# A change to a kernel

A Trainium2 kernel in raw Bass. Each change is traced through the code before it is run; then its result is given, and at the end why.

## The inputs

From the reference program:

~~~python
D_MODEL = 1024
BATCH = 1
SEQ = 1024
DEPTH = 1
D_MIX = D_MODEL
A_HEADS = 8
A_HEAD_DIM = 64
D_A = A_HEADS * A_HEAD_DIM
B_GROUPS = 8
B_GROUP_DIM = 64
D_B = B_GROUPS * B_GROUP_DIM
D_IN = 2 * D_A + D_B
CHUNK = 128
N_EXPERTS = 64
TOP_K = 8
N_EXPERT_GROUPS = 8
TOPK_GROUPS = 4
D_EXPERT = 256
D_SHARED = 256
ROUTED_SCALE = 2.5
EXPERT_BLOCK = 128
EPS = 1e-6
kernel_name = "hybrid_sgu_fnet_moe_encoder"
_drawn_inputs = setup_inputs
def setup_inputs(seed: int = 0) -> dict:
    key = jax.random.key(seed)
    ks = jax.random.split(key, 22)
    f32 = jnp.float32
    L = DEPTH
    def nrm(k, shape, scale):
        return jax.random.normal(k, shape, f32) * scale
    return {
        "x": jax.random.normal(ks[0], (BATCH, SEQ, D_MODEL), f32),
        "norm1_g": 1.0 + nrm(ks[1], (L, D_MODEL), 0.01),
        "w_in": nrm(ks[2], (L, D_MODEL, D_IN), D_MODEL ** -0.5),
        "sgu_ln_g": 1.0 + nrm(ks[3], (L, D_A), 0.01),
        "sgu_ln_b": nrm(ks[4], (L, D_A), 0.02),
        "w_spatial": nrm(ks[5], (L, A_HEADS, CHUNK, CHUNK), CHUNK ** -0.5),
        "b_spatial": 1.0 + nrm(ks[6], (L, A_HEADS, CHUNK), 0.01),
        "out_norm_a_g": 1.0 + nrm(ks[7], (L, D_A), 0.01),
        "out_norm_b_g": 1.0 + nrm(ks[8], (L, D_B), 0.01),
        "w_out": nrm(ks[9], (L, D_MIX, D_MODEL), D_MIX ** -0.5),
        "norm2_g": 1.0 + nrm(ks[10], (L, D_MODEL), 0.01),
        "w_router": nrm(ks[11], (L, D_MODEL, N_EXPERTS), D_MODEL ** -0.5),
        "router_bias": nrm(ks[12], (L, N_EXPERTS), 0.01),
        "w_gate": nrm(ks[13], (L, N_EXPERTS, D_MODEL, D_EXPERT), D_MODEL ** -0.5),
        "w_up": nrm(ks[14], (L, N_EXPERTS, D_MODEL, D_EXPERT), D_MODEL ** -0.5),
        "w_down": nrm(ks[15], (L, N_EXPERTS, D_EXPERT, D_MODEL), D_EXPERT ** -0.5),
        "ws_gate": nrm(ks[16], (L, D_MODEL, D_SHARED), D_MODEL ** -0.5),
        "ws_up": nrm(ks[17], (L, D_MODEL, D_SHARED), D_MODEL ** -0.5),
        "ws_down": nrm(ks[18], (L, D_SHARED, D_MODEL), D_SHARED ** -0.5),
        "final_norm_g": 1.0 + nrm(ks[19], (D_MODEL,), 0.01),
    }
def setup_inputs(seed=0):
    import zlib
    import numpy as np
    out = dict(_drawn_inputs(seed))
    spreads = {}
    factors = {}
    for name, (base, spread) in spreads.items():
        noise = np.random.default_rng([zlib.crc32(name.encode()), seed]).standard_normal(out[name].shape)
        drawn = base * np.exp(spread * noise) if base else spread * noise
        out[name] = __import__('jax').numpy.asarray(drawn.astype(out[name].dtype))
    for name, factor in factors.items():
        out[name] = (out[name] * factor).astype(out[name].dtype)
    return out
~~~

## The kernel

This version passes the check below. Parts that the changes do not touch are left out, as marked.

~~~python
from contextlib import ExitStack
import concourse.bass as bass
from concourse import mybir
P = 128
D = 1024
S = 1024
NC = S // P
KD = D // P
DA = 512
NH = 8
HD = DA // NH
NE = 64
# ... lines 13 to 22 left out
TAB = NITEM + 8
# ... lines 24 to 38 left out
R8 = 0.5 ** 0.5
HALF = NC // 2
# ... lines 41 to 44 left out
def build(nc, x, g1, w_in, ln_g, ln_b, wsT, bsT, ga, gb, w_out, g2, w_router, rbias, wg, wu, wd,
          sg, su, sd, dft_pos, dft_ch, gf, out, hn_d, y_d):
    ctx = ExitStack()
    with ctx:
        top = [nc.sbuf_base]
        def place(name, shape, dt, at=None):
            size = 2 if dt in (BF16, F16) else 4
            n = size
            for s in shape[1:]:
                n *= s
            n = (n + 31) // 32 * 32
            if at is None:
                at = top[0]
                top[0] += n
            return nc.alloc_sbuf_tensor_at(name, shape, dt, offset=at)
        base0 = top[0] = (top[0] + 63) // 64 * 64
        KB = 1024
        X_AT = base0
        T_AT = X_AT + 32 * KB
        W_AT = T_AT + 32 * KB
        U_AT = W_AT + 48 * KB
        V_AT = U_AT + 16 * KB
        Z_AT = V_AT + 16 * KB
        S_AT = Z_AT + 16 * KB
        D_AT = S_AT + 8 * KB
        R_AT = D_AT + 8 * KB
# ... lines 71 to 79 stand in the diff
        w_out_sb = place("w_out_sb", [P, KD, D], F32, W_AT)
        w_out_high = [place("w_out_high0", [P, 4, D], F32R, U_AT), place("w_out_high1", [P, 4, D], F32R, Z_AT)]
# ... lines 82 to 88 stand in the diff
        sd_high = place("sd_high", [P, KF, D], F32R, X_AT + 16 * KB)
        hq_high = place("hq_high", [P, 3, KF, P], F32R, X_AT + 24 * KB)
        hq_rest = place("hq_rest", [P, 3, KF, P], F32R, X_AT + 28 * KB)
        xq_high = place("xq_high", [P, 2, KD, P], F32R, Z_AT)
# ... lines 93 to 109 stand in the diff
        gb_row = place("gb_row", [P, DA], F32, R_AT + 10 * KB)
        pick = [place("pick0", [P, 2, TOPK, P], F16, R_AT), place("pick1", [P, 2, TOPK, P], F16, R_AT + 6 * KB + 256)]
        rt_a = place("rt_a", [P, NC, NE], F32, R_AT + 4 * KB)
# ... lines 113 to 125 left out
        ob = place("ob", [P, TURN, D], F32, S_AT)
        xTl = place("xTl", [P, KD, P], F32R, R_AT + 4 * KB)
        g2_row = place("g2_row", [P, D], F32)
# ... lines 129 to 135 stand in the diff
        hs = place("hs", [P, F], F32, C_AT)
        hh = place("hh", [P, F], F32, C_AT + KB)
        hTh = place("hTh", [P, KF, P], F32R, C_AT + 2 * KB)
        wsp = place("wsp", [P, NH, P], F32)
# ... lines 140 to 155 left out
        ident = place("ident", [P, P], F32)
# ... lines 157 to 163 left out
        rs = place("rs", [P, 5, NC], F32)
# ... lines 165 to 198 left out
        ps = [ctx.enter_context(nc.psum_tensor(f"ps{i}", [P, 512], F32)) for i in range(6)]
        ps_out = ctx.enter_context(nc.psum_tensor("ps_out", [P, 1024], F32))
        ps += [ps_out[:, 0:512], ps_out[:, 512:1024]]
        def sem(name):
            return ctx.enter_context(nc.semaphore(name))
        s_x = [sem(f"rows_in{c}") for c in range(NC)]
        s_wi = [sem(f"w_in_uv_then_other_in{k}") for k in range(KD)]
        s_g1, s_small = sem("g1_in"), sem("small_in")
# ... lines 207 to 216 stand in the diff
        s_bf, s_v, s_va, s_vd, s_y, s_sqb, s_rb, s_yb, s_tb, s_tbe = (sem(n) for n in (
            "butterfly", "V_done", "V_evac_act", "V_evac_dve", "Y_done", "sqb", "rstdb", "yb_ready", "yb_tr",
            "yb_evac"))
        s_wo, s_hx, s_sq2, s_r2, s_hn, s_t3, s_t3a, s_t3d, s_rt, s_sc = (sem(n) for n in (
            "w_out_done", "h_ready", "sq2", "rstd2", "hn_rows", "hn_tr", "hn_evac_act", "hn_evac_dve", "router_done",
            "scores_ready"))
        s_woh, s_wol, s_ch, s_cl = (sem(n) for n in ("w_out_high", "w_out_rest", "cat_and_shared_x_high", "cat_and_shared_x_rest"))
        s_hst = [sem(f"hn_stored{i}") for i in range(2)]
        s_q, s_ssi, s_hm, s_sdn, s_y0, s_dz = (sem(n) for n in (
            "shared_gu", "shared_silu", "shared_h", "shared_down", "shared_evac", "dump_zeroed"))
        s_sgh, s_sgl = sem("shared_weights_high"), sem("shared_weights_rest")
# ... lines 228 to 263 left out
        spread = lambda ap, n: ap.rearrange("(a n) -> a n", a=1).to_broadcast([P, n])
# ... lines 265 to 284 left out
        block = ctx.enter_context(nc.Block())
# ... lines 286 to 301 stand in the diff
            for dst, src in ((ga_row[:, :], spread(ga, DA)), (gb_row[:, :], spread(gb, DA)),
                             (g2_row[:, :], spread(g2, D)), (rb_row[:, :], spread(rbias, NE)),
# ... lines 304 to 322 stand in the diff
            sp.dma_start(sgu_w[:, 1, :, :], su.rearrange("(p k) f -> p k f", k=KD)).then_inc(s_sh_in, 16)
# ... lines 324 to 326 left out
            for c in range(NC):
                sp.wait_ge(s_hn, c + 1)
                sp.dma_start(hn_v[c, :, 0:D], rows[:, c % 2, :]).then_inc(s_hst[c % 2], 16)
# ... lines 330 to 332 left out
            sp.dma_start(gates_v[:, :, D:], rt_a[:, :, :]).then_inc(s_gst, 16)
# ... lines 334 to 407 left out
            for c in range(2):
                sp.dma_start(yb_in[:, c, :], yv2[c]).then_inc(s_x[c], 16)
# ... lines 410 to 414 left out
        def _(pe):
            def turn_rows(src, banks, count=KD):
                for k in range(count):
# ... lines 418 to 475 stand in the diff
            for h in range(NH):
                if h >= 4:
# ... lines 478 to 497 stand in the diff
                    pe.wait_ge(s_vd, s0 - 1)
                pe.wait_ge(s_bf, TERMS_AFTER[s0])
# ... lines 500 to 525 stand in the diff
                    if s0 <= HALF:
                        tr = pe.transpose(to, block_, ident[:, :])
                    else:
                        tr = pe.matmul(to, block_, swap[:, :], start=True, stop=True)
                tr.then_inc(s_tb, 1)
            def w_o(c, ks, splits):
# ... lines 532 to 540 left out
                for half in range(2):
                    cols_ = slice(half * 512, (half + 1) * 512)
                    for k in ks:
                        high, rest = w_out_high[k // 4][:, k % 4, cols_], w_out_rest[:, k, cols_]
                        products = ((cat_high, high), (cat_high, rest), (cat_rest, high))
                        for n, (x_, w_) in enumerate(products):
                            mm = pe.matmul(ps[2 * (c % 2) + half][:, :], x_[:, c % 2, k, :], w_,
                                           start=(k == 0 and n == 0), stop=(k == KD - 1 and n == 2))
                if ks[-1] == KD - 1:
# ... lines 550 to 558 stand in the diff
                            w_o(1, range(4), 1)
# ... lines 560 to 569 left out
            def router(c):
# ... lines 571 to 574 left out
                for k in range(KD):
                    mm = pe.matmul(ps[6 + c % 2][:, 0:NE], T[:, k, c * P:(c + 1) * P], wr_sb[:, k, :],
# ... lines 577 to 799 left out
        def _(act):
# ... lines 801 to 803 left out
            def sq1(c):
                act.wait_ge(s_x[c], 16)
# ... lines 806 to 862 stand in the diff
                act.activation(cat_high[:, c, ks, :], T[:, ks, c * P:(c + 1) * P], ACT.Copy).then_inc(s_ch, 1)
            def high_w_out(k):
                if k == 0:
                    act.wait_ge(s_wo_in, 32)
                    act.wait_ge(s_ta, NC)
# ... lines 868 to 879 stand in the diff
                        act.wait_ge(s_sqa, NC)
# ... lines 881 to 894 stand in the diff
                    part_of_cat(0, slice(0, 4), 7)
            part_of_cat(0, slice(4, KD), NC)
            part_of_cat(1, slice(4, KD), NC)
            def split_cat(c):
                act.wait_ge(s_wo, c - 1)
                act.activation(cat_high[:, c % 2, :, :], T[:, :, c * P:(c + 1) * P], ACT.Copy).then_inc(s_ch, 1)
            def high_sgu(pieces):
# ... lines 902 to 904 left out
                for m in pieces:
                    part = slice(m % 2 * 4, m % 2 * 4 + 4)
# ... lines 907 to 1097 left out
            act.activation(ob_high[:, 1, :], ob[:, 1, :], ACT.Copy).then_inc(s_obh, 1)
            act.wait_ge(s_dn, last + 1)
            act.activation(ob_high[:, TURN - 1, :], ps_out[:, :], ACT.Copy).then_inc(s_obh, 1)
            for c in range(NC):
                act.wait_ge(s_sum, c + 1)
                act.wait_ge(s_sq2, NC) if c == 0 else act.wait_ge(s_sqf, c)
# ... lines 1104 to 1123 stand in the diff
                dv.wait_ge(s_lr, c + 1)
# ... lines 1125 to 1193 stand in the diff
                                               in0=by_pair(ps[from_[0] % 2][:, :])[:, :, from_[1]],
                                               scalar=rs[:, 2, from_[0]:from_[0] + 1],
                                               in1=by_pair(gb_row[:, :])[:, :, to], op0=ALU.mult, op1=ALU.mult)
            def part_rest(c, ks, splits):
                dv.wait_ge(s_ch, splits)
                dv.tensor_tensor(cat_rest[:, c, ks, :], T[:, ks, c * P:(c + 1) * P], cat_high[:, c, ks, :].bitcast(F32),
# ... lines 1200 to 1211 stand in the diff
                    r = s0 - 1
                    dv.wait_ge(s_rb, r + 1)
                    n = ROWS_AFTER[r - 1] if r else 0
                    normed(n, slice(0, P), (r, slice(0, P))).then_inc(s_yb, 1)
                    if 1 <= r < HALF:
# ... lines 1217 to 1224 stand in the diff
            def rest_cat(c):
                dv.wait_ge(s_ch, SPLITS + c - 1)
                dv.wait_ge(s_wo, c - 1)
                dv.tensor_tensor(cat_rest[:, c % 2, :, :], T[:, :, c * P:(c + 1) * P],
                                 cat_high[:, c % 2, :, :].bitcast(F32), ALU.subtract).then_inc(s_cl, 1)
            count = [0]
            def step(ins):
                count[0] += 1
                ins.then_inc(s_rv, 1)
# ... lines 1234 to 1239 left out
            def rest_sgu(pieces):
                for m in pieces:
                    dv.wait_ge(s_sgh, m + 1)
                    part = slice(m % 2 * 4, m % 2 * 4 + 4)
# ... lines 1244 to 1250 left out
            def rest_x(c):
                dv.wait_ge(s_ch, SPLITS + NC - 2 + c + 1)
                high, rest = shared_x(c)
                dv.tensor_tensor(rest, T[:, :, c * P:(c + 1) * P], high.bitcast(F32), ALU.subtract).then_inc(s_cl, 1)
# ... lines 1255 to 1531 left out
        def _(gp):
# ... lines 1533 to 1555 left out
            gp.sem_inc(s_cst, 1)
            roots = [0]
            def inverse_root(dst, src, done):
                roots[0] += 1
                gp.tensor_scalar(dst, src, EPS, None, ALU.add).then_inc(s_eps, 1)
                gp.wait_ge(s_eps, roots[0])
                gp.tensor_tensor(dst, dst, mhalf[:, :], ALU.pow).then_inc(done, 1)
            def rstd(norm, c, squares, done):
                gp.wait_ge(squares, c + 1)
# ... lines 1565 to 1578 stand in the diff
                gp.tensor_tensor(v_sb[:, c, :], v_sb[:, c, :], lng_row[:, :], ALU.mult).then_inc(s_vp, 1)
                gp.wait_ge(s_vp, 2 * c + 1)
                gp.tensor_tensor(v_sb[:, c, :], v_sb[:, c, :], lnb_row[:, :], ALU.add).then_inc(s_vp, 1)
# ... lines 1582 to 1679 left out
            for c in range(2, NC):
                gp.wait_ge(s_x[c], 48)
                if c == 2:
                    for u in range(TURN):
                        n = last_turn(gp)
                        gp.wait_ge(s_add[u], n * 16)
                        gp.sem_inc(s_turn, 1)
# ... lines 1687 to 1694 stand in the diff
    if not isinstance(value, int) or value > 0:
# ... lines 1696 to 1704 left out
def dft_tables():
    import numpy as np
# ... lines 1707 to 1718 stand in the diff
    import numpy as np
# ... lines 1720 to 1728 left out
    rows = DA + np.arange(DA).reshape(-1, P)[:, channel_order()].reshape(-1)
# ... lines 1730 to 1742 left out
~~~

## The check

Each version is built for the chip and then run in the instruction-level simulator with its race detector on. The run must end, and the outputs must be finite and agree with the reference within bounds. A version can fail by a data race, a semaphore race, a deadlock, NaN or inf, wrong values, a read of memory that it has not written, or a refusal by the build. The simulator fills memory that was never written with NaN and refuses most reads of bytes that still belong to an earlier tile. The race detector takes semaphore waits and drains, with what follows from them, as order. Queue order serves between TensorE's matmuls and transposes, except in the row-tile case below; on another engine it does not order a compute instruction's write after an earlier compute instruction's read, whatever the distance. It also counts as data races, when nothing orders them, two engines on one PSUM bank and 32-partition quadrant, reads included; two matmuls from different row tiles of one tiling mode into one bank and quadrant; and two Pool instructions in which different Q7 cores both read or both write the same 16 partitions, the cores being counted from each operand's start partition. A wait on an engine's compute instruction covers its earlier compute instructions. Most reads of SBUF or PSUM bytes last written under another tensor's name are refused, padding included.

## Change 1, to the kernel above

~~~diff
--- before.py
+++ after.py
@@ -71,9 +71,14 @@
         top[0] = R_AT + 12 * KB
         xh = place("xh", [P, NC, D], F32, X_AT)
         T = place("T", [P, KD, S], F32, T_AT)
-        w_in_sb = place("w_in_sb", [P, KD, 3 * DA], F32, W_AT)
+        w_in_sb = place("w_in_sb", [P, KD, 2 * DA], F32, W_AT)
+        w_b_sb = place("w_b_sb", [P, KD, DA], F32, W_AT + 32 * KB)
         w_in_high = place("w_in_high", [P, KD, 2 * DA], F32R, X_AT)
-        w_in_rest = place("w_in_rest", [P, KD, 3 * DA], F32R, W_AT)
+        w_in_rest = place("w_in_rest", [P, KD, 2 * DA], F32R, W_AT)
+        w_b_high = place("w_b_high", [P, KD, DA], F32R, T_AT)
+        w_b_rest = place("w_b_rest", [P, KD, DA], F32R, W_AT + 32 * KB)
+        zb = place("zb", [P, HALF, DA], F32, T_AT + 16 * KB)
+        za_far = place("za_far", [P, HALF, DA], F32, T_AT + 24 * KB)
         x_ring = place("x_ring", [P, 2, D], F32, Z_AT)
         xt_rest = place("xt_rest", [P, 2, KD, P], F32R, Z_AT + 8 * KB)
         xt_high = place("xt_high", [P, 2, KD, P], F32R, D_AT)
@@ -82,7 +87,7 @@
         w_out_rest = place("w_out_rest", [P, KD, D], F32R, W_AT)
         cat_high = place("cat_high", [P, 2, KD, P], F32R, V_AT)
         cat_rest = place("cat_rest", [P, 2, KD, P], F32R, V_AT + 8 * KB)
-        U = place("U", [P, 8, 4, P], F32, W_AT + 32 * KB)
+        U = place("U", [P, 8, DA], F32, W_AT + 32 * KB)
         sgu_w = place("sgu_w", [P, 2, KD, F], F32, W_AT + 32 * KB)
         sgu_high = place("sgu_high", [P, 2, KD, F], F32R, X_AT)
         sgu_rest = place("sgu_rest", [P, 2, KD, F], F32R, W_AT + 32 * KB)
@@ -93,17 +98,13 @@
         xq_rest = place("xq_rest", [P, 2, KD, P], F32R, Z_AT + 8 * KB)
         u_sb = place("u_sb", [P, NC, DA], F32, U_AT)
         v_sb = place("v_sb", [P, NC, DA], F32, V_AT)
-        ab = place("ab", [P, 2, 4, 512], F32, V_AT)
         yb = place("yb", [P, NC, DA], F32, V_AT)
-        zT = place("zT", [P, 4, S], F32, Z_AT)
         rows = place("rows", [P, 2, D], F32, S_AT)
-        dt = place("dt", [P, 2, 4, P], F32, R_AT)
+        dt = place("dt", [P, 2, DA], F32, R_AT)
         V = place("V", [P, 2, 4, 2, P], F32, S_AT)
-        dpos = place("dpos", [P, 2, HALF + 1, P], F32, D_AT)
-        swap = place("swap", [P, P], F32, D_AT + 5 * KB)
+        dpos = place("dpos", [P, HALF + 1, 3, P], F32, D_AT)
         sd_w = place("sd_w", [P, KF, D], F32, D_AT)
         sd_rest = place("sd_rest", [P, KF, D], F32R, D_AT)
-        g1_row = place("g1_row", [P, D], F32, R_AT)
         lng_row = place("lng_row", [P, DA], F32, R_AT + 4 * KB)
         lnb_row = place("lnb_row", [P, DA], F32, R_AT + 6 * KB)
         ga_row = place("ga_row", [P, DA], F32, R_AT + 8 * KB)
@@ -129,7 +130,9 @@
         idx_all = place("idx_all", [P, TAB], I32, top[0] - 4 * KB)
         row_all = place("row_all", [P, TAB], I32, top[0] - 3 * KB)
         le = place("le", [P, 4, NE], F32, top[0] - 2 * KB)
-        dch = place("dch", [P, 3, 2, P], F32)
+        dch = place("dch", [P, 2, P], F32)
+        swap = place("swap", [P, P], F32)
+        g1_col = place("g1_col", [P, KD], F32)
         C_AT = top[0] - 3 * KB
         scores = place("scores", [P, NC, NE], F32, C_AT)
         mask = place("mask", [P, NC, NE], BF16, C_AT + 2 * KB)
@@ -207,10 +210,9 @@
         s_wib, s_dft, s_wo_in, s_sh_in, s_gst, s_gf = s_wi[0:6]
         s_lr, s_eps = sem("v_rstd"), sem("eps_added")
         s_cst, s_mk, s_info = sem("consts_ready"), sem("const_made"), sem("table_rows")
-        s_sq, s_r1, s_xs, s_t1, s_t1a, s_t1d = (sem(n) for n in (
-            "sq1", "rstd1", "xn_rows", "xn_tr", "xn_evac_act", "xn_evac_dve"))
-        s_za, s_ge, s_ln, s_vp, s_zb, s_ze = (sem(n) for n in (
-            "za_done", "gelu_done", "ln_step", "v_ready", "zb_done", "zT_ready"))
+        s_sq, s_r1, s_t1 = (sem(n) for n in ("sq1", "rstd1", "x_turned"))
+        s_za, s_ge, s_ln, s_vp, s_ze = (sem(n) for n in (
+            "z_group_done", "z_evac_act", "ln_step", "v_ready", "z_far_half_combined"))
         s_wih, s_wil, s_xth, s_xtl = (sem(n) for n in ("w_in_high", "w_in_rest", "xT_high", "xT_rest"))
         s_sg, s_ya, s_sqa, s_ra, s_yn, s_ta, s_tae = (sem(n) for n in (
             "sgu_done", "ya_ready", "sqa", "rstda", "ya_normed", "ya_tr", "ya_evac"))
@@ -286,16 +288,18 @@
         @block.sync
         def _(sp):
             sp.dma_start(x_ring[:, 0, :], x_v[0]).then_inc(s_x[0], 16)
-            sp.dma_start(g1_row[:, :], spread(g1, D)).then_inc(s_g1, 16)
+            sp.dma_start(g1_col[:, :], g1.rearrange("(p k) -> p k", k=KD)).then_inc(s_g1, 16)
             w_in_v = w_in.rearrange("(p k) e -> p k e", k=KD)
             for k in range(KD):
-                if k == 1:
+                if k == 2:
                     sp.dma_start(x_ring[:, 1, :], x_v[1]).then_inc(s_x[1], 16)
-                sp.dma_start(w_in_sb[:, k, 0:2 * DA], w_in_v[:, k, 0:2 * DA]).then_inc(s_wi[k], 16)
+                sp.dma_start(w_in_sb[:, k, :], w_in_v[:, k, 0:2 * DA]).then_inc(s_wi[k], 16)
             def next_x(c):
-                sp.wait_ge(s_xs, c - 1)
+                sp.wait_ge(s_t1, c - 1)
+                sp.wait_ge(s_sq, c - 1)
                 sp.dma_start(x_ring[:, c % 2, :], x_v[c]).then_inc(s_x[c], 16)
             next_x(2)
+            sp.dma_start(w_b_sb[:, :, :], w_in_v[:, :, 2 * DA:]).then_inc(s_wib, 16)
             sp.dma_start(lng_row[:, :], spread(ln_g, DA)).then_inc(s_small, 16)
             sp.dma_start(lnb_row[:, :], spread(ln_b, DA)).then_inc(s_small, 16)
             next_x(3)
@@ -304,19 +308,16 @@
                              (wsp[:, :, :], wsT.rearrange("h q p -> q h p")), (bsp[:, :], bsT),
                              (wr_sb[:, :, :], w_router.rearrange("(p k) e -> p k e", k=KD))):
                 sp.dma_start(dst, src).then_inc(s_small, 16)
-            next_x(4)
-            sp.dma_start(w_in_sb[:, :, 2 * DA:], w_in_v[:, :, 2 * DA:]).then_inc(s_wib, 16)
-            for c in range(5, NC):
+            for c in range(4, NC):
                 next_x(c)
             sp.wait_ge(s_cst, 1)
             sp.dma_start(dump_flat, zero[:, None, :].to_broadcast([P, KD, P])).then_inc(s_dz, 16)
             sp.dma_start(dump2_flat, zero[:, None, :].to_broadcast([P, KD, P])).then_inc(s_dz, 16)
-            sp.wait_ge(s_za, 2 * NC)
+            sp.dma_start(dch[:, :, :], dft_ch).then_inc(s_dft, 16)
+            sp.wait_ge(s_za, len(Z_GROUPS))
+            sp.dma_start(dpos[:, :, :, :], dft_pos).then_inc(s_dft, 16)
             for c in range(NC):
                 sp.dma_start(xh[:, c, :], x_v[c]).then_inc(s_x[c], 16)
-            sp.dma_start(dpos[:, :, :, :], dft_pos).then_inc(s_dft, 16)
-            sp.dma_start(dch[:, :, :, :], dft_ch).then_inc(s_dft, 16)
-            sp.wait_ge(s_zb, 8)
             sp.dma_start(w_out_sb[:, :, :], w_out.rearrange("(k p) d -> p k d", p=P)).then_inc(s_wo_in, 16)
             sp.wait_ge(s_v, HALF + 1)
             sp.dma_start(sgu_w[:, 0, :, :], sg.rearrange("(p k) f -> p k f", k=KD)).then_inc(s_sh_in, 16)
@@ -418,58 +419,55 @@
                     last = pe.transpose(ps[banks[k // 4]][:, (k % 4) * P:(k % 4 + 1) * P], src[:, k:D:KD], ident[:, :])
                 return last
             def turn_x(c):
-                pe.wait_ge(s_xs, c + 1)
+                pe.wait_ge(s_x[c], 16)
                 if c >= 2:
-                    pe.wait_ge(s_t1a, c - 1)
-                    pe.wait_ge(s_t1d, c - 1)
-                turn_rows(rows[:, c % 2, :], (0, 1) if c % 2 == 0 else (6, 7)).then_inc(s_t1, 1)
-            def z_a_products(c, half, k):
-                cols_ = slice(half * DA, (half + 1) * DA)
-                high, rest = w_in_high[:, k, cols_], w_in_rest[:, k, cols_]
+                    pe.wait_ge(s_xtl, 2 * (c - 1))
+                turn_rows(x_ring[:, c % 2, :], (0, 1) if c % 2 == 0 else (6, 7)).then_inc(s_t1, 1)
+            def z_products(c, part, k):
+                if part < 2:
+                    cols_ = slice(part * DA, (part + 1) * DA)
+                    high, rest = w_in_high[:, k, cols_], w_in_rest[:, k, cols_]
+                else:
+                    high, rest = w_b_high[:, k, :], w_b_rest[:, k, :]
                 for n, (x_, w_) in enumerate(((xt_high, high), (xt_high, rest), (xt_rest, high))):
-                    mm = pe.matmul(ps[2 + 2 * (c % 2) + half][:, :], x_[:, c % 2, k, :], w_,
+                    mm = pe.matmul(ps[2 + GROUP_NO[c, part] % 4][:, :], x_[:, c % 2, k, :], w_,
                                    start=(k == 0 and n == 0), stop=(k == KD - 1 and n == 2))
                 return mm
-            def z_a(c):
-                pe.wait_ge(s_xth, c + 1)
-                pe.wait_ge(s_xtl, c + 1)
-                if c == 0:
-                    for k in range(KD):
-                        if k == 4:
-                            turn_x(1)
-                        pe.wait_ge(s_wih, k + 1)
-                        pe.wait_ge(s_wil, k + 1)
-                        for half in range(2):
-                            mm = z_a_products(c, half, k)
-                            if k == KD - 1:
-                                mm.then_inc(s_za, 1)
-                    return
-                for half in range(2):
-                    if c >= 2:
-                        pe.wait_ge(s_ge, 2 * (c - 2) + half + 1)
-                    for k in range(KD):
-                        mm = z_a_products(c, half, k)
-                    mm.then_inc(s_za, 1)
-            def z_b(g):
-                th, et = g // 4, g % 4
-                if g == 0:
-                    pe.wait_ge(s_wib, 32)
-                if g < 4:
-                    pe.wait_ge(s_ge, 2 * (NC - 2) + g + 1)
-                else:
-                    pe.wait_ge(s_ze, g - 3)
+            def first_z():
                 for k in range(KD):
-                    mm = pe.matmul(ps[2 + g % 4][:, :], w_in_sb[:, k, 2 * DA + et * P:2 * DA + (et + 1) * P],
-                                   T[:, k, th * 512:(th + 1) * 512], start=(k == 0), stop=(k == KD - 1))
-                mm.then_inc(s_zb, 1)
+                    if k == 4:
+                        turn_x(1)
+                    pe.wait_ge(s_xth, 1 + k // 4)
+                    pe.wait_ge(s_xtl, 1 + k // 4)
+                    pe.wait_ge(s_wih, k + 1)
+                    pe.wait_ge(s_wil, k + 1)
+                    for half in range(2):
+                        mm = z_products(0, half, k)
+                        if k == KD - 1:
+                            mm.then_inc(s_za, 1)
+            def z(c, part):
+                pe.wait_ge(s_xth, 2 * c + 2)
+                pe.wait_ge(s_xtl, 2 * c + 2)
+                n = GROUP_NO[c, part]
+                if n >= 4:
+                    earlier = Z_GROUPS[n - 4]
+                    if earlier in ON_ACT:
+                        pe.wait_ge(s_ge, act_count(earlier))
+                    else:
+                        pe.wait_ge(s_ze, earlier[0] - HALF + 1)
+                if n == 4:
+                    pe.wait_ge(s_wih, KD + 4)
+                    pe.wait_ge(s_wil, KD + 4)
+                for k in range(KD):
+                    mm = z_products(c, part, k)
+                mm.then_inc(s_za, 1)
             pe.wait_ge(s_cst, 1)
             turn_x(0)
-            for c in range(NC):
-                if 1 <= c < NC - 1:
+            first_z()
+            for c, part in Z_GROUPS[2:]:
+                if part == 1 and c + 1 < NC:
                     turn_x(c + 1)
-                z_a(c)
-            for g in range(4):
-                z_b(g)
+                z(c, part)
             free4 = (0, 1, 6, 7)
             pe.wait_ge(s_vp, 2 * NC)
             pe.wait_ge(s_small, 16 * 9)
@@ -478,20 +476,20 @@
                     pe.wait_ge(s_ya, h - 3)
                 pe.matmul(ps[free4[h % 4]][:, :], wsp[:, h, :], v_sb[:, :, h * HD:(h + 1) * HD],
                           start=True, stop=True).then_inc(s_sg, 1)
-            for g in range(4, 8):
-                z_b(g)
-            pe.wait_ge(s_ya, NH)
-            for c in range(NC):
+            def turn_a(c):
                 pe.wait_ge(s_yn, c + 1)
-                if c >= 4:
-                    pe.wait_ge(s_tae, c - 3)
+                if c < 2:
+                    pe.wait_ge(s_ya, NH)
+                else:
+                    pe.wait_ge(s_tae, c - 1)
                 for k in range(4):
-                    tr = pe.transpose(ps[free4[c % 4]][:, k * P:(k + 1) * P], u_sb[:, c, k * P:(k + 1) * P], ident[:, :])
+                    tr = pe.transpose(ps[6 + c % 2][:, k * P:(k + 1) * P], u_sb[:, c, k * P:(k + 1) * P], ident[:, :])
                 tr.then_inc(s_ta, 1)
-            terms = {0: [(0, 0)], 4: [(1, 0)], 1: [(2, 0), (3, 2)], 2: [(4, 0), (5, 2)], 3: [(6, 0), (7, 1)]}
-            def chan(s0):
+            terms = {0: [(0, 0)], 4: [(1, 0)], 1: [(2, 0), (3, 1)], 2: [(4, 0), (5, 1)], 3: [(6, 1), (7, 0)]}
+            def posn(s0):
                 if s0 < 2:
-                    pe.wait_ge(s_ze, 8)
+                    pe.wait_ge(s_ge, len(ON_ACT))
+                    pe.wait_ge(s_ze, HALF)
                     pe.wait_ge(s_dft, 48)
                 else:
                     pe.wait_ge(s_va, s0 - 1)
@@ -500,26 +498,29 @@
                 for pair in range(4):
                     bank = ps[2 + 2 * (s0 % 2) + pair // 2]
                     for n, (a, m) in enumerate(terms[s0]):
-                        mm = pe.matmul(bank[:, (pair % 2) * 256:(pair % 2 + 1) * 256], U[:, a, pair, :],
-                                       dch[:, m, :, :], start=(n == 0), stop=(n == len(terms[s0]) - 1))
+                        mm = pe.matmul(bank[:, (pair % 2) * 256:(pair % 2 + 1) * 256], U[:, a, pair * P:(pair + 1) * P],
+                                       dpos[:, s0, m:m + 2, :], start=(n == 0), stop=(n == len(terms[s0]) - 1))
                 mm.then_inc(s_v, 1)
-            def posn(s0):
+            def chan(s0):
                 pe.wait_ge(s_va, s0 + 1)
                 pe.wait_ge(s_vd, s0 + 1)
                 if s0 < 2:
-                    pe.wait_ge(s_tae, NC)
+                    pe.wait_ge(s_ya, NH)
                 else:
                     pe.wait_ge(s_yb, ROWS_AFTER[s0 - 2])
-                for ri in range(2):
-                    mm = pe.matmul(ps[s0 % 2][:, :], dpos[:, ri, s0, :], V[:, s0 % 2, :, ri, :],
-                                   start=(ri == 0), stop=(ri == 1))
+                for pair in range(4):
+                    for ri in range(2):
+                        mm = pe.matmul(ps[s0 % 2][:, pair * P:(pair + 1) * P], V[:, s0 % 2, pair, ri, :], dch[:, ri, :],
+                                       start=(ri == 0), stop=(ri == 1))
                 mm.then_inc(s_y, 1)
             def turn_b(n):
                 s0 = ROW_ORDER[n]
                 pe.wait_ge(s_yb, n + 1)
                 if n == 0:
                     pe.wait_ge(s_mk, CONSTS)
-                if n >= 2:
+                if n < 2:
+                    pe.wait_ge(s_tae, NC)
+                else:
                     pe.wait_ge(s_tbe, n - 1)
                 for k in range(4):
                     block_, to = yb[:, YB_AT[s0], k * P:(k + 1) * P], ps[6 + n % 2][:, k * P:(k + 1) * P]
@@ -550,9 +551,15 @@
                     mm.then_inc(s_wo, 1)
             for s0 in range(HALF + 3):
                 if s0 <= HALF:
-                    chan(s0)
+                    posn(s0)
+                if s0 == 2:
+                    for c in range(2, 5):
+                        turn_a(c)
                 if 1 <= s0 <= HALF + 1:
-                    posn(s0 - 1)
+                    chan(s0 - 1)
+                if s0 == 1 or s0 == 2:
+                    for c in range(*((0, 2) if s0 == 1 else (5, NC))):
+                        turn_a(c)
                 if s0 >= 2:
                     for n in range(ROWS_AFTER[s0 - 3] if s0 > 2 else 0, ROWS_AFTER[s0 - 2]):
                         if n == NC - 1:
@@ -806,57 +813,69 @@
                 if c:
                     act.wait_ge(s_sq, c)
                 square(x_ring[:, c % 2, :], D ** -0.5, 0, c, s_sq)
-            def evac_x(c):
+            def split_x(c):
                 act.wait_ge(s_t1, c + 1)
-                act.activation(T[:, 0:4, c * P:(c + 1) * P], ps[0 if c % 2 == 0 else 6][:, :].rearrange(
-                    "p (k t) -> p k t", k=4), ACT.Copy).then_inc(s_t1a, 1)
-            def gelu(c):
-                for half, dst in enumerate((u_sb, v_sb)):
-                    act.wait_ge(s_za, 2 * c + half + 1)
-                    act.activation(dst[:, c, :], ps[2 + 2 * (c % 2) + half][:, :], ACT.Gelu).then_inc(s_ge, 1)
-            def split_x(c):
-                act.wait_ge(s_t1a, c + 1)
-                act.wait_ge(s_t1d, c + 1)
                 if c >= 2:
-                    act.wait_ge(s_za, 2 * (c - 1))
-                act.activation(xt_high[:, c % 2, :, :], T[:, :, c * P:(c + 1) * P], ACT.Copy).then_inc(s_xth, 1)
+                    act.wait_ge(s_za, CHUNK_DONE[c - 2])
+                for half in range(2):
+                    act.activation(xt_high[:, c % 2, half * 4:half * 4 + 4, :], ps[(0, 6)[c % 2] + half][:, :].rearrange(
+                        "p (k t) -> p k t", k=4), ACT.Copy).then_inc(s_xth, 1)
+            def evac(c, part):
+                act.wait_ge(s_za, GROUP_NO[c, part] + 1)
+                act.wait_ge(s_r1, c + 1)
+                to, how = ((u_sb, ACT.Gelu), (v_sb, ACT.Gelu), (zb, ACT.Copy))[part]
+                act.activation(to[:, c, :], ps[2 + GROUP_NO[c, part] % 4][:, :], how,
+                               scale=rs[:, 0, c:c + 1]).then_inc(s_ge, 1)
             def high_w_in(k):
                 act.wait_ge(s_wi[k], 16)
-                act.activation(w_in_high[:, k, :], w_in_sb[:, k, 0:2 * DA], ACT.Copy).then_inc(s_wih, 1)
-            sq1(0)
-            high_w_in(0)
-            for c in range(NC):
-                evac_x(c)
-                split_x(c)
-                if c == 0:
-                    high_w_in(1)
-                    high_w_in(2)
-                    sq1(1)
-                    for k in range(3, KD):
-                        high_w_in(k)
-                if c + 2 < NC:
-                    sq1(c + 2)
-                if c >= 1:
-                    gelu(c - 1)
-            gelu(NC - 1)
-            def evac_z(g):
-                act.wait_ge(s_zb, g + 1)
-                act.activation(zT[:, g % 4, (g // 4) * 512:(g // 4 + 1) * 512], ps[2 + g % 4][:, :],
-                               ACT.Copy).then_inc(s_ze, 1)
-            for g in range(4):
-                evac_z(g)
+                if k == 0:
+                    act.wait_ge(s_g1, 16)
+                act.activation(w_in_high[:, k, :], w_in_sb[:, k, :], ACT.Copy, scale=g1_col[:, k:k + 1]).then_inc(s_wih, 1)
+            def high_w_b(m):
+                act.wait_ge(s_wib, 32)
+                for k in (2 * m, 2 * m + 1):
+                    ins = act.activation(w_b_high[:, k, :], w_b_sb[:, k, :], ACT.Copy, scale=g1_col[:, k:k + 1])
+                ins.then_inc(s_wih, 1)
+            split_x(0)
+            for k in range(KD):
+                high_w_in(k)
+                if k == 2:
+                    sq1(0)
+            split_x(1)
+            sq1(1)
+            for m in range(4):
+                high_w_b(m)
+            for c, part in Z_GROUPS[0:4]:
+                evac(c, part)
+            evac(0, 2)
+            split_x(2)
+            sq1(2)
+            evac(1, 2)
+            for c in range(2, NC):
+                if c + 1 < NC:
+                    split_x(c + 1)
+                    sq1(c + 1)
+                for part in (1, 2, 0):
+                    if (c, part) in ON_ACT:
+                        evac(c, part)
+            def evac_v(s0):
+                act.wait_ge(s_v, s0 + 1)
+                if s0 >= 2:
+                    act.wait_ge(s_y, s0 - 1)
+                act.activation(V[:, s0 % 2, 0:2, :, :], ps[2 + 2 * (s0 % 2)][:, :].rearrange(
+                    "p (r i q) -> p r i q", r=2, i=2), ACT.Copy).then_inc(s_va, 1)
+            def evac_a(c):
+                act.wait_ge(s_ta, c + 1)
+                act.activation(T[:, 0:4, c * P:(c + 1) * P], ps[6 + c % 2][:, :].rearrange(
+                    "p (k t) -> p k t", k=4), ACT.Copy).then_inc(s_tae, 1)
+            evac_v(0)
             act.wait_ge(s_sq, NC)
             act.wait_ge(s_ya, NH)
             for c in range(NC):
                 if c:
                     act.wait_ge(s_sqa, c)
                 square(u_sb[:, c, :], DA ** -0.5, 1, c, s_sqa)
-            for g in range(4, 8):
-                evac_z(g)
-            for c in range(NC):
-                act.wait_ge(s_ta, c + 1)
-                act.activation(T[:, 0:4, c * P:(c + 1) * P], ps[(0, 1, 6, 7)[c % 4]][:, :].rearrange(
-                    "p (k t) -> p k t", k=4), ACT.Copy).then_inc(s_tae, 1)
+            evac_v(1)
             def part_of_cat(c, ks, turned):
                 act.wait_ge(s_tae, NC)
                 act.wait_ge(s_tbe, turned)
@@ -868,12 +887,11 @@
                     act.wait_ge(s_bf, BUTTERFLY)
                 act.activation(w_out_high[k // 4][:, k % 4, :], w_out_sb[:, k, :], ACT.Copy).then_inc(s_woh, 1)
             for s0 in range(HALF + 3):
-                if s0 <= HALF:
-                    act.wait_ge(s_v, s0 + 1)
-                    if s0 >= 2:
-                        act.wait_ge(s_y, s0 - 1)
-                    act.activation(V[:, s0 % 2, 0:2, :, :], ps[2 + 2 * (s0 % 2)][:, :].rearrange(
-                        "p (r i q) -> p r i q", r=2, i=2), ACT.Copy).then_inc(s_va, 1)
+                if 2 <= s0 <= HALF:
+                    evac_v(s0)
+                if s0 == 2:
+                    for c in range(2, 5):
+                        evac_a(c)
                 if 1 <= s0 <= HALF + 1:
                     act.wait_ge(s_y, s0)
                     if s0 == 1:
@@ -881,14 +899,17 @@
                     else:
                         act.wait_ge(s_sqb, s0 - 1)
                     square(ps[(s0 - 1) % 2][:, :], DA ** -0.5, 2, s0 - 1, s_sqb)
+                if s0 == 1 or s0 == 2:
+                    for c in range(*((0, 2) if s0 == 1 else (5, NC))):
+                        evac_a(c)
                 if s0 >= 2:
                     for n in range(ROWS_AFTER[s0 - 3] if s0 > 2 else 0, ROWS_AFTER[s0 - 2]):
                         act.wait_ge(s_tb, n + 1)
                         act.activation(T[:, 4:8, ROW_ORDER[n]:S:NC], ps[6 + n % 2][:, :].rearrange(
                             "p (k t) -> p k t", k=4), ACT.Copy).then_inc(s_tbe, 1)
-                if 1 <= s0 <= KD // 2:
-                    high_w_out(2 * s0 - 2)
-                    high_w_out(2 * s0 - 1)
+                if 2 <= s0 <= KD // 2 + 1:
+                    high_w_out(2 * s0 - 4)
+                    high_w_out(2 * s0 - 3)
                 if s0 == HALF:
                     part_of_cat(1, slice(0, 4), 5)
                 if s0 == HALF + 1:
@@ -1104,20 +1125,8 @@
                 square(ya_in[:, c, :], D ** -0.5, 4, c, s_sqf)
         @block.vector
         def _(dv):
-            def norm_x(c):
-                dv.wait_ge(s_r1, c + 1)
-                if c >= 2:
-                    dv.wait_ge(s_t1, c - 1)
-                if c == 0:
-                    dv.wait_ge(s_g1, 16)
-                dv.scalar_tensor_tensor(out=rows[:, c % 2, :], in0=x_ring[:, c % 2, :], scalar=rs[:, 0, c:c + 1],
-                                        in1=g1_row[:, :], op0=ALU.mult, op1=ALU.mult).then_inc(s_xs, 1)
-            def evac_x(c):
-                dv.wait_ge(s_t1, c + 1)
-                dv.tensor_copy(T[:, 4:8, c * P:(c + 1) * P], ps[1 if c % 2 == 0 else 7][:, :].rearrange(
-                    "p (k t) -> p k t", k=4)).then_inc(s_t1d, 1)
             def norm_v(c):
-                dv.wait_ge(s_ge, 2 * c + 2)
+                dv.wait_ge(s_ge, act_count((c, 1)))
                 dv.bn_stats(bst[:, c, :], v_sb[:, c, :]).then_inc(s_ln, 1)
                 dv.wait_ge(s_ln, 3 * c + 1)
                 dv.bn_aggr(bag[:, c, :], bst[:, c, :]).then_inc(s_ln, 1)
@@ -1125,69 +1134,90 @@
                 dv.tensor_scalar(v_sb[:, c, :], v_sb[:, c, :], bag[:, c, 0:1], vr[:, c:c + 1], ALU.subtract,
                                  ALU.mult).then_inc(s_ln, 1)
             def rest_x(c):
-                dv.wait_ge(s_xth, c + 1)
-                if c >= 2:
-                    dv.wait_ge(s_za, 2 * (c - 1))
-                dv.tensor_tensor(xt_rest[:, c % 2, :, :], T[:, :, c * P:(c + 1) * P],
-                                 xt_high[:, c % 2, :, :].bitcast(F32), ALU.subtract).then_inc(s_xtl, 1)
+                for half in range(2):
+                    dv.wait_ge(s_xth, 2 * c + half + 1)
+                    part = slice(half * 4, half * 4 + 4)
+                    dv.tensor_tensor(xt_rest[:, c % 2, part, :], ps[(0, 6)[c % 2] + half][:, :].rearrange(
+                        "p (k t) -> p k t", k=4), xt_high[:, c % 2, part, :].bitcast(F32), ALU.subtract).then_inc(s_xtl, 1)
             def rest_w_in(k):
                 dv.wait_ge(s_wih, k + 1)
-                dv.tensor_tensor(w_in_rest[:, k, 0:2 * DA], w_in_sb[:, k, 0:2 * DA],
-                                 w_in_high[:, k, :].bitcast(F32), ALU.subtract).then_inc(s_wil, 1)
-            norm_x(0)
-            for c in range(NC):
-                evac_x(c)
-                if c == 0:
-                    rest_w_in(0)
-                rest_x(c)
-                if c == 0:
-                    for k in range(1, KD):
-                        if k == 4:
-                            norm_x(1)
-                        rest_w_in(k)
-                if c + 2 < NC:
-                    norm_x(c + 2)
-                if c >= 1:
-                    norm_v(c - 1)
-            norm_v(NC - 1)
+                dv.scalar_tensor_tensor(out=w_in_rest[:, k, :], in0=w_in_sb[:, k, :], scalar=g1_col[:, k:k + 1],
+                                        in1=w_in_high[:, k, :].bitcast(F32), op0=ALU.mult, op1=ALU.subtract).then_inc(s_wil, 1)
+            def rest_w_b(m):
+                dv.wait_ge(s_wih, KD + m + 1)
+                for k in (2 * m, 2 * m + 1):
+                    ins = dv.scalar_tensor_tensor(out=w_b_rest[:, k, :], in0=w_b_sb[:, k, :], scalar=g1_col[:, k:k + 1],
+                                                  in1=w_b_high[:, k, :].bitcast(F32), op0=ALU.mult, op1=ALU.subtract)
+                ins.then_inc(s_wil, 1)
+            steps = [0]
+            def fly(*instructions):
+                for ins in instructions:
+                    steps[0] += 1
+                    ins.then_inc(s_bf, 1)
+                dv.wait_ge(s_bf, steps[0])
+            a, b = za_far, zb
+            dif, tot = dt[:, 0, :], dt[:, 1, :]
+            def far_half(c):
+                dv.wait_ge(s_za, GROUP_NO[c, 2] + 1)
+                dv.wait_ge(s_r1, c + 1)
+                near, far = zb[:, c - HALF, :], ps[2 + GROUP_NO[c, 2] % 4][:, :]
+                fly(dv.scalar_tensor_tensor(out=a[:, c - HALF, :], in0=far, scalar=rs[:, 0, c:c + 1], in1=near,
+                                            op0=ALU.mult, op1=ALU.add))
+                fly(dv.scalar_tensor_tensor(out=near, in0=far, scalar=rs[:, 0, c:c + 1], in1=near,
+                                            op0=ALU.mult, op1=ALU.subtract))
+                dv.sem_inc(s_ze, 1)
+            def turned(j, r):
+                fly(*(dv.scalar_tensor_tensor(out=U[:, j + im, :], in0=part, scalar=r, in1=b[:, 2 * im, :],
+                                              op0=ALU.mult, op1=ALU.add)
+                      for im, part in ((0, dif), (1, tot))))
+            rest_x(0)
+            for k in range(KD):
+                rest_w_in(k)
+            rest_x(1)
+            for m in range(4):
+                rest_w_b(m)
+            norm_v(0)
+            rest_x(2)
+            norm_v(1)
+            for c in range(2, NC):
+                if c + 1 < NC:
+                    rest_x(c + 1)
+                norm_v(c)
+                if c >= HALF:
+                    far_half(c)
+            fly(dv.tensor_tensor(dif, b[:, 1, :], b[:, 3, :], ALU.subtract),
+                dv.tensor_tensor(tot, b[:, 1, :], b[:, 3, :], ALU.add),
+                dv.tensor_tensor(U[:, 6:8, :], a[:, 0:2, :], a[:, 2:4, :], ALU.add))
+            fly(dv.tensor_tensor(U[:, 0, :], U[:, 6, :], U[:, 7, :], ALU.add))
+            turned(2, R8)
+            fly(dv.tensor_tensor(U[:, 4:6, :], a[:, 0:2, :], a[:, 2:4, :], ALU.subtract))
+            fly(dv.tensor_tensor(U[:, 1, :], U[:, 6, :], U[:, 7, :], ALU.subtract))
+            turned(6, -R8)
+            assert steps[0] == BUTTERFLY
             dv.wait_ge(s_small, 16 * 9)
+            dv.wait_ge(s_ge, len(ON_ACT))
             for h in range(NH):
                 dv.wait_ge(s_sg, h + 1)
                 heads = u_sb[:, :, h * HD:(h + 1) * HD]
                 dv.scalar_tensor_tensor(out=heads, in0=ps[(0, 1, 6, 7)[h % 4]][:, :].rearrange(
                     "p (c d) -> p c d", c=NC), scalar=bsp[:, h:h + 1], in1=heads, op0=ALU.add,
                     op1=ALU.mult).then_inc(s_ya, 1)
-            for c in range(NC):
+            def normed_a(c):
                 dv.wait_ge(s_ra, c + 1)
                 dv.scalar_tensor_tensor(out=u_sb[:, c, :], in0=u_sb[:, c, :], scalar=rs[:, 1, c:c + 1],
                                         in1=ga_row[:, :], op0=ALU.mult, op1=ALU.mult).then_inc(s_yn, 1)
-            steps = [0]
-            def fly(*instructions):
-                for ins in instructions:
-                    steps[0] += 1
-                    ins.then_inc(s_bf, 1)
-                dv.wait_ge(s_bf, steps[0])
-            a, b = ab[:, 0, :, :], ab[:, 1, :, :]
-            dif, tot = dt[:, 0, :, :], dt[:, 1, :, :]
-            pair4 = lambda t: t.rearrange("p r (a q) -> p a r q", q=P)
-            for et in range(4):
-                dv.wait_ge(s_ze, 5 + et)
-                near, far = zT[:, et, 0:512], zT[:, et, 512:1024]
-                fly(dv.tensor_tensor(a[:, et, :], near, far, ALU.add),
-                    dv.tensor_tensor(b[:, et, :], near, far, ALU.subtract))
-                fly(dv.tensor_tensor(dif[:, et, :], b[:, et, 128:256], b[:, et, 384:512], ALU.subtract),
-                    dv.tensor_tensor(tot[:, et, :], b[:, et, 128:256], b[:, et, 384:512], ALU.add))
-            def turned(j, r):
-                fly(*(dv.scalar_tensor_tensor(out=U[:, j + im, :, :], in0=part, scalar=r,
-                                              in1=b[:, :, 256 * im:256 * im + 128], op0=ALU.mult, op1=ALU.add)
-                      for im, part in ((0, dif), (1, tot))))
-            fly(dv.tensor_tensor(U[:, 6:8, :, :], pair4(a[:, :, 0:256]), pair4(a[:, :, 256:512]), ALU.add))
-            fly(dv.tensor_tensor(U[:, 0, :, :], U[:, 6, :, :], U[:, 7, :, :], ALU.add))
-            turned(2, R8)
-            fly(dv.tensor_tensor(U[:, 4:6, :, :], pair4(a[:, :, 0:256]), pair4(a[:, :, 256:512]), ALU.subtract))
-            fly(dv.tensor_tensor(U[:, 1, :, :], U[:, 6, :, :], U[:, 7, :, :], ALU.subtract))
-            turned(6, -R8)
-            assert steps[0] == BUTTERFLY
+            def evac_v(s0):
+                dv.wait_ge(s_v, s0 + 1)
+                if s0 >= 2:
+                    dv.wait_ge(s_y, s0 - 1)
+                dv.tensor_copy(V[:, s0 % 2, 2:4, :, :], ps[3 + 2 * (s0 % 2)][:, :].rearrange(
+                    "p (r i q) -> p r i q", r=2, i=2)).then_inc(s_vd, 1)
+            evac_v(0)
+            normed_a(0)
+            normed_a(1)
+            evac_v(1)
+            for c in range(2, NC):
+                normed_a(c)
             def normed(c, to, from_):
                 by_pair = lambda t: t.rearrange("p (r q) -> p r q", q=P)
                 return dv.scalar_tensor_tensor(out=by_pair(yb[:, YB_AT[ROW_ORDER[c]], :])[:, :, to],
@@ -1200,12 +1230,8 @@
                                  ALU.subtract).then_inc(s_cl, 1)
             low, own, high = slice(0, 2 * LOW), slice(2 * LOW, 2 * LOW + 2 * SELF), slice(2 * LOW + 2 * SELF, P)
             for s0 in range(HALF + 2):
-                if s0 <= HALF:
-                    dv.wait_ge(s_v, s0 + 1)
-                    if s0 >= 2:
-                        dv.wait_ge(s_y, s0 - 1)
-                    dv.tensor_copy(V[:, s0 % 2, 2:4, :, :], ps[3 + 2 * (s0 % 2)][:, :].rearrange(
-                        "p (r i q) -> p r i q", r=2, i=2)).then_inc(s_vd, 1)
+                if 2 <= s0 <= HALF:
+                    evac_v(s0)
                 if s0 == HALF + 1:
                     part_rest(1, slice(0, 4), 1)
                 if s0 >= 1:
@@ -1217,8 +1243,8 @@
                         normed(n + 1, low, (r, high))
                         normed(n + 1, own, (r, own))
                         normed(n + 1, high, (r, low)).then_inc(s_yb, 1)
-                    if r < KD // 2:
-                        for k in (2 * r, 2 * r + 1):
+                    if r >= 1:
+                        for k in (2 * r - 2, 2 * r - 1):
                             dv.wait_ge(s_woh, k + 1)
                             dv.tensor_tensor(w_out_rest[:, k, :], w_out_sb[:, k, :],
                                              w_out_high[k // 4][:, k % 4, :].bitcast(F32), ALU.subtract).then_inc(s_wol, 1)
@@ -1565,14 +1591,11 @@
                 inverse_root(rs[:, norm, c:c + 1], ms[:, norm, c:c + 1], done)
             rstd(0, 0, s_sq, s_r1)
             rstd(0, 1, s_sq, s_r1)
-            for step_ in range(NC + 1):
-                if step_ + 2 < NC:
-                    rstd(0, step_ + 2, s_sq, s_r1)
-                if step_ == 0:
-                    continue
-                if step_ == 1:
+            for c in range(NC):
+                if c >= 1 and c + 1 < NC:
+                    rstd(0, c + 1, s_sq, s_r1)
+                if c == 0:
                     gp.wait_ge(s_small, 16 * 9)
-                c = step_ - 1
                 gp.wait_ge(s_ln, 3 * c + 2)
                 inverse_root(vr[:, c:c + 1], bag[:, c, 1:2], s_lr)
                 gp.wait_ge(s_ln, 3 * (c + 1))
@@ -1687,8 +1710,14 @@
                 gp.dma_start(ya_in[:, c, :], yv2[c], accum_op=ALU.add).then_inc(s_yl[c], 16)
             for c in range(NC):
                 rstd(4, c, s_sqf, s_rf)
-BUTTERFLY = 24
-TERMS_AFTER = [18, 20, 21, 24, 22]
+BUTTERFLY = 18
+TERMS_AFTER = [12, 14, 15, 18, 16]
+Z_GROUPS = [(0, 0), (0, 1), (1, 1), (1, 0), (0, 2), (1, 2)] + [(c, part) for c in range(2, 8) for part in (1, 2, 0)]
+ON_ACT = [group for group in Z_GROUPS if group[1] < 2 or group[0] < HALF]
+GROUP_NO = {group: n for n, group in enumerate(Z_GROUPS)}
+CHUNK_DONE = [5, 6] + [3 * c + 3 for c in range(2, 8)]
+def act_count(group):
+    return ON_ACT.index(group) + 1
 CONSTS = 15
 SPLITS = 4
 def after(eng, semaphore, value):
@@ -1707,12 +1736,14 @@
     q = np.arange(P)[:, None, None]
     s = NC * np.arange(P)[None, None, :] + np.arange(NC)[None, :, None]
     th = 2 * np.pi * ((q * s) % S) / S
-    pos = np.stack([np.cos(th), np.sin(th)], axis=1)[:, :, :NC // 2 + 1] / 256.0
+    C, Sn = np.cos(th) / 256.0, np.sin(th) / 256.0
+    sides = [(C, -Sn, -C), (-C, Sn, C), (C, -Sn, -C), (-Sn, -C, Sn), (C, -Sn, -C)]
+    pos = np.stack([np.stack([t[:, s0] for t in three], 1) for s0, three in enumerate(sides)], 1)
     k = np.arange(64)
     th = 2 * np.pi * (np.outer(k, k) % 64) / 64
     C = np.kron(np.eye(2), np.cos(th))
     Sn = np.kron(np.eye(2), np.sin(th))
-    ch = np.stack([np.stack([C, -Sn], 1), np.stack([Sn, C], 1), np.stack([-Sn, -C], 1)], 1)
+    ch = np.stack([C, Sn], 1)
     ch = np.ascontiguousarray(ch[..., channel_order()])
     return pos.astype(np.float32), ch.astype(np.float32)
 def kernel(**inputs):
~~~

### Trace

1. Inventory, in diff order.
- SBUF: `w_in_sb` and `w_in_rest` become 32 KB at W_AT. `w_b_sb` and `w_b_rest` sit at W_AT+32 KB, `w_b_high` at T_AT, `zb` and `za_far` in T's upper half. `U` and `dt` are reshaped, `dpos` becomes [P,5,3,P] at D_AT, and `ab`, `zT`, `g1_row` go.
- Tail of SBUF: `dch` shrinks to [P,2,P], `swap` and `g1_col` are placed after it, and `C_AT = top[0] - 3 * KB` is unchanged.
- Semaphores: `s_xs`, `s_t1a`, `s_t1d`, `s_zb` go; `s_za`, `s_ge`, `s_ze` are recounted.
- SP: g1 as a column, w_b load moved, dch and dpos loads moved.
- PE: x turned raw, `z_products` over 24 groups, `turn_a`, `posn` before `chan`.
- ACT and DVE: splits straight from PSUM, scaled evacuation, new butterfly, w_out splits one trip later.
- Pool: rstd loop. Constants and DFT tables are new.

2. Does the load order reuse semaphores safely? `s_wib` is s_wi[0], and its second 16 comes after `next_x(2)` waits `s_sq` 1. `sq1(0)` follows `high_w_in(2)` on ACT, so the wait for 16 is already past. `s_dft` is s_wi[1]: 16+16+16 = 48, as `pe.wait_ge(s_dft, 48)` asks. The ring slot of x(c) is freed by both `s_t1` and `s_sq` at c-1.

3. Raw x and banks. `turn_x(2)` writes banks 0 and 1 after `s_xtl` 2, which `rest_x(0)` gives after reading both; ACT's reads precede through `s_xth`. `split_x(2)` waits CHUNK_DONE[0]=5: groups 0, 1 and 4 hold chunk 0. Chunk 1 has 2, 3, 5, so 6. Chunk 2 has 6, 7, 8, so 9. These match.

4. Z groups. n=4 reuses bank 2 after ge 1. n=5 waits ge 2, n=6 waits act_count((1,1))=3. At the end n=22 waits (6,1) on ACT, and n=23 waits (6,2) by `s_ze` 3, given after both bank reads have been waited in `fly`. ACT evacuates in ON_ACT order, so the counts hold. w_b needs wih and wil 12 = 8+4, and n == 4 waits exactly that. Can a cycle form? `split_x(7)` needs za 18 (chunk 5), whose slots need chunk 4 at most, including `far_half(4)`, which precedes `rest_x(7)` on DVE. Pool's `rstd(0, c+1)` needs `sq1(c+1)`, which precedes `evac(c, ...)` on ACT. No cycle forms.

5. Is the s_x reload a semaphore race? The xh loads wait za 24; z(7,2) waited `evac(6,1)`, which follows `sq1(7)` and its wait. It is ordered. The same za wait covers X_AT (`w_in_high`), W_AT and D_AT (`xt_high`).

6. Butterfly count: far halves 8, then 3 gives 11, U0 12, turned 14, U4:6 15, U1 16, turned 18. BUTTERFLY is 18 and TERMS_AFTER [12,14,15,18,16] fits terms 0 to 4. U overwrites `w_b_rest` only after `far_half(7)` saw z(7,2) finish.

7. Signs. `near` becomes far minus near, so b is negated. For s0=1, G = U2 - iU3 negated needs (-C,Sn) and (Sn,C); sides 1 gives those at m=0 and m=1. For s0=3, G = U6 + iU7 negated needs (-C,Sn) and (-Sn,-C); (-Sn,-C,Sn) gives them at m=1 and m=0, as `terms` names. s0=2 takes (C,-Sn) and (-Sn,-C). `chan` forms Re·C + Im·Sn, the real part. The values are right.

8. Later pipeline. `turn_a(0..1)` uses banks 6 and 7 after `s_ya` 8, then `s_tae` c-1. `turn_b` waits `s_tae` 8. `posn(0..1)` takes banks 2 to 5 after all evacuations. w_out pieces: ACT trips 2 to 5 make k 0 to 7, DVE r=1 to 4 consumes them. DVE at r=1 waits woh 2, which ACT gives at the end of trip 2, needing only the rows of r=0. This part closes. PSUM sources are single per DVE instruction and the SBUF inputs start at partition 0, so the VectorE page's quadrant warning does not bite.

9. Tail of SBUF, in bytes. Let G be the start of `g2_row`, which is placed at the top with 4096 bytes. `idx_all` is at G, `row_all` at G+1024, `le` at G+2048 to G+3072. Then `dch` takes 2·128·4 = 1024 at G+4096, `swap` 512, `g1_col` 32, so top = G+5664. C_AT = G+5664-3072 = G+2592. Before the change, `dch` was 3·2·128·4 = 3072 bytes and C_AT was G+4096, exactly `dch`.

10. What now lies under C_AT? `scores` [P,8,64] F32 takes G+2592 to G+4640. Its chunks 0 to 4 and most of 5 fall inside `g2_row`, columns 648 to 1023. `scores[:, 0, :]` covers g2 columns 648 to 711. The end of `le` (480 bytes) also falls on scores chunks 0 and 1.

11. Is `g2_row` dead by then? It is loaded once, in the `s_small` list. The names `s_hn` and `rows[:, c % 2, :]` show hn rows made chunk by chunk, and norm2's gain is g2. `router(c)` writes `ps[6 + c % 2]`, two banks for eight chunks, so scores(0) must leave PSUM before router(2). The exact hn and scores lines are left out. With hn pipelined into the router, hn of a later chunk reads g2 columns 648 onward after scores(0) has been written there under another name. No printed line moves or reloads `g2_row`.

12. Could it appear as a race first? If the scores(0) write and a later hn read have no chain between them, the detector could name it. If ACT squares the later chunk after writing scores(0), the chain ACT to Pool to DVE orders them, and the read is plainly of another tensor's bytes.

13. Weighing: the DFT, counts and banks close. The shifted `C_AT` puts `scores` over live `g2_row`. The forecast is a refused read of `g2_row` bytes last written as `scores`, with a data race on those bytes as the next likeliest form and wrong values behind it.

Verdict before the run: it reads memory that it has not written, or goes out of bounds (chance of passing: 10 in 100).

### Result

The version failed with a data race.

~~~text
RaceCondition: Single-core race (core 0)
READ(g2_row_108) without proper synchronization with prior op WRITE(scores_115) which is Activation instruction #115, but this READ is only synchronized with Activation instructions through #113.
Prior Instruction I-5205 : ACT Activation wait:S[router_done]>=1 out=[dt.float32@scores_115_set:[[512, 128], [1, 64]]] in=[dt.float32@ps_out_set:[[1024, 128], [1, 64]], 0, 1, 0] func=ActivationFunctionType.Sigmoid  update:S[scores_ready]++1
Current Instruction I-6856 : DVE TensorScalarPtr wait:S[hn_stored0]>=16 out=[dt.float32@rows_80_set:[[2048, 128], [1, 1024]]] in=[dt.float32@xh_49_set+2048:[[8192, 128], [1, 1024]], dt.float32@rs_144_set+26:[[40, 128], [1, 1]], dt.float32@g2_row_108_set:[[1024, 128], [1, 1024]]] op0=AluOpType.mult reverse0=False op1=AluOpType.mult reverse1=False apply_transpose=False is_tensor_scalar_addr=False is_scalar_tensor_tensor=True is_tensor_tensor_scan=False negate_second_output=False  update:S[hn_rows]++1
~~~

## Trying a fix

Steps 9 to 12: ACT #115 writes `scores` chunk 0 over `g2_row`; DVE's `rows` product for chunk 2 (`xh`+2048, `rs`+26) is ordered only through #113. `C_AT` assumed 3072 bytes, but `dch`, `swap` and `g1_col` total 1568; reserving the difference restores it.

~~~diff
--- before.py
+++ after.py
@@ -134,5 +134,6 @@
         swap = place("swap", [P, P], F32)
         g1_col = place("g1_col", [P, KD], F32)
-        C_AT = top[0] - 3 * KB
+        C_AT = top[0] - (KB + 512 + 32)
+        top[0] = C_AT + 3 * KB
         scores = place("scores", [P, NC, NE], F32, C_AT)
         mask = place("mask", [P, NC, NE], BF16, C_AT + 2 * KB)
~~~

`C_AT` becomes G+4096, the end of `g2_row`, and the top G+7168, both as before the change, so no new space is asked. `scores` now covers `dch`, `swap` and `g1_col`; their readers finish before `router_done` through PE's queue and its waits on `s_wih` and `s_wil`. The main risk is a later fault that this race hid. Chance of passing: 90 in 100.

The patched version passed the check.

The pass bears out the cause: with `C_AT` back at the end of `g2_row`, the race is gone, though the patched version was not run on a chip. The patch cures the overlap by placement and adds no wait. That the router's matmuls follow the last uses of `dch` and `swap` on PE rests on lines left out; the passing run is the evidence for it. It gives up the 1504 bytes by which the change had lowered the top. The literal `KB + 512 + 32` must follow any later resize.

## Why change 1 failed

The check decides the case: overlapping accesses on two engines, at least one of them a write, need an order by semaphores or drains. Before the change none was needed between `scores` and `g2_row`, since `dch` took exactly the 3 KB that `C_AT` steps back. A chip could be harmed: the Trainium skill's page "Trainium Architecture — The Big Picture" calls unsynced concurrent access to the same memory a real hazard. A wait that put the read after the write would not save the gain values, which the write would already have replaced; only an order that put the write after the last read of `g2_row` would keep them.

The trace in hindsight. Steps 9 to 11 reached the real cause with the right numbers; the form was misjudged. Step 13 ranks a refused read first. That needs the write to come before the hn read in order, which step 12 only supposed: "If ACT squares the later chunk after writing scores(0)". The message shows no such chain.

Step 11's remark that scores(0) must leave PSUM before router(2) does not order hn(2), which can be made ahead of router(2). The printed two-slot `rows[:, c % 2, :]` with `s_hst[c % 2]` lets hn(2) reuse the slot once chunk 0 is stored, and nothing printed makes it wait for scores(0), so a race was the natural form.

Step 4 says that `sq1(c+1)` precedes `evac(c, ...)` on ACT; for chunk 1, `evac(1, 1)` and `evac(1, 0)` come before `sq1(2)`. That makes no cycle, because they need only the rstd of chunk 1.

Step 10 omitted `mask`, at G+4640 to G+5664, over the rest of `dch`, `swap` and `g1_col`. In the patched version `scores` covers those three tensors instead, and the run shows no harm from it. The 480-byte overlap of `le` and `scores` is gone there too.

To carry over. When a tensor placed just before a `top[0] - constant` alias changes size, or new ones are placed there, recompute the alias in bytes against the tensor below it. If a live operand is covered, look for a semaphore chain from the new write to each later read before forecasting a stale read over a race.
